# A change to a kernel

A Trainium2 kernel in raw Bass. Each change is traced through the code before it is run; then its result is given, and at the end why.

## The inputs

From the reference program:

~~~python
D_MODEL = 1024
BATCH = 1
SEQ = 1024
DEPTH = 1
DEC_BATCH = 1
DEC_SEQ = 256
PAST_LEN = 128
GRID_W = 64
WIN_H = 8
WIN_W = 16
NA_HEADS = 8
NA_HEAD_DIM = 64
D_NA = NA_HEADS * NA_HEAD_DIM
RWKV_HEADS = 8
RWKV_HEAD_DIM = 64
D_RWKV = RWKV_HEADS * RWKV_HEAD_DIM
DECAY_LORA = 64
ICLR_LORA = 64
GATE_LORA = 128
N_DIR = 2
D_FF = 4 * D_MODEL
N_BRANCH = 2
D_SHIFT = 3 * D_RWKV + N_DIR * DECAY_LORA + N_DIR * ICLR_LORA + GATE_LORA
D_IN = 3 * D_NA + D_SHIFT + N_BRANCH * D_MODEL
RMS_EPS = 1e-6
GN_EPS = 64e-5
kernel_name = 'hybrid_natten_rwkv7_encoder'
_drawn_inputs = setup_inputs
def setup_inputs(seed: int = 0) -> dict:
    key = jax.random.key(seed)
    ks = jax.random.split(key, 32)
    f32 = jnp.float32
    def nrm(k, shape, scale):
        return jax.random.normal(k, shape, f32) * scale
    return {
        'x_prompt': nrm(ks[0], (BATCH, SEQ, D_MODEL), 1.0),
        'x_sample': nrm(ks[1], (DEC_BATCH, DEC_SEQ, D_MODEL), 1.0),
        'w_in': nrm(ks[2], (DEPTH, D_MODEL, D_IN), D_MODEL ** -0.5),
        'b_gate': nrm(ks[3], (DEPTH, N_BRANCH * D_MODEL), 0.1),
        'rpb': nrm(ks[4], (DEPTH, NA_HEADS, 2 * WIN_H - 1, 2 * WIN_W - 1), 0.1),
        'mu_prev': jax.random.uniform(ks[5], (DEPTH, D_SHIFT), f32, 0.0, 0.5),
        'mu_next': jax.random.uniform(ks[6], (DEPTH, D_SHIFT), f32, 0.0, 0.5),
        'w0': jax.random.uniform(ks[7], (DEPTH, N_DIR, D_RWKV), f32, -6.0, -0.5),
        'w2': nrm(ks[8], (DEPTH, N_DIR, DECAY_LORA, D_RWKV), 0.1),
        'a0': nrm(ks[9], (DEPTH, N_DIR, D_RWKV), 0.1),
        'a2': nrm(ks[10], (DEPTH, N_DIR, ICLR_LORA, D_RWKV), 0.1),
        'g2': nrm(ks[11], (DEPTH, GATE_LORA, D_RWKV), GATE_LORA ** -0.5),
        'k_k': 0.85 + nrm(ks[12], (DEPTH, D_RWKV), 0.02),
        'k_a': 1.0 + nrm(ks[13], (DEPTH, D_RWKV), 0.02),
        'r_k': nrm(ks[14], (DEPTH, RWKV_HEADS, RWKV_HEAD_DIM), 0.1),
        'ln_w': 1.0 + nrm(ks[15], (DEPTH, D_RWKV), 0.02),
        'ln_b': nrm(ks[16], (DEPTH, D_RWKV), 0.02),
        'w_proj_a': nrm(ks[17], (DEPTH, D_NA, D_MODEL), D_NA ** -0.5),
        'w_proj_b': nrm(ks[18], (DEPTH, D_RWKV, D_MODEL), D_RWKV ** -0.5),
        'w_out': nrm(ks[19], (DEPTH, D_MODEL, D_MODEL), D_MODEL ** -0.5),
        'w_up': nrm(ks[20], (DEPTH, D_MODEL, D_FF), D_MODEL ** -0.5),
        'w_down': nrm(ks[21], (DEPTH, D_FF, D_MODEL), D_FF ** -0.5),
        'norm_pre_mix': 1.0 + nrm(ks[22], (DEPTH, D_MODEL), 0.02),
        'norm_post_mix': 1.0 + nrm(ks[23], (DEPTH, D_MODEL), 0.02),
        'norm_pre_ffn': 1.0 + nrm(ks[24], (DEPTH, D_MODEL), 0.02),
        'norm_post_ffn': 1.0 + nrm(ks[25], (DEPTH, D_MODEL), 0.02),
    }
def setup_inputs(seed=0):
    import zlib
    import numpy as np
    out = dict(_drawn_inputs(seed))
    spreads = {}
    factors = {'k_k': 10.674,
     'k_a': 3.349,
     'ln_w': 11.079,
     'ln_b': 12.224,
     'norm_post_mix': 10.631,
     'norm_pre_ffn': 39.087,
     'norm_post_ffn': 58.468,
     'rpb': 6.24}
    for name, (base, spread) in spreads.items():
        noise = np.random.default_rng([zlib.crc32(name.encode()), seed]).standard_normal(out[name].shape)
        drawn = base * np.exp(spread * noise) if base else spread * noise
        out[name] = __import__('jax').numpy.asarray(drawn.astype(out[name].dtype))
    for name, factor in factors.items():
        out[name] = (out[name] * factor).astype(out[name].dtype)
    return out
~~~

## The kernel

This version passes the check below. Parts that the changes do not touch are left out, as marked.

~~~python
import concourse.bass as bass
from concourse import mybir
from contextlib import ExitStack
F32 = mybir.dt.float32
ACT = mybir.ActivationFunctionType
ALU = mybir.AluOpType
AX = mybir.AxisListType
P = 128
D = 1024
KD = D // P
TP, TS = 1024, 256
T = TP + TS
NT = T // P
GROUPS = ((0, 512), (512, 512), (1024, 256))
NG = len(GROUPS)
GRID_W = 64
WIN_H, WIN_W = 8, 16
HD = 64
CT = 4
# ... lines 20 to 24 left out
C = 64
NC = T // C
NC_P = TP // C
BT = 256
NB = T // BT
NB_P = TP // BT
# ... lines 31 to 37 stand in the diff
PM_MUP, PM_MUN, PM_BG, PM_G1, PM_G2 = 0, 15, 30, 46, 54
PM_RK = 62
NPC = 9
PM_EPS = PM_RK + CT * NPC
PM_ZERO = PM_EPS + 3
PM_N = PM_ZERO + 1
(W0A, W0B, A0A, A0B, K_K, K_A, R_K, LN_W, LN_B, K_1A) = range(10)
CN_ID, CN_ONES, CN_MEAN = 0, 128, 256
CN_N = 384
# ... lines 47 to 53 stand in the diff
E_WL, E_AL, E_GL = 12, 13, 14
def bcast(ap, n):
    return ap.to_broadcast([ap.shape[0], n])
def split_tiles(ctx, nc, name, shape):
    return [ctx.enter_context(nc.sbuf_tensor(f"{name}{part}", shape, mybir.dt.float32r))[
        tuple(slice(None) for _ in shape)] for part in ("h", "l")]
class Steps:
    def __init__(self, eng, sem, base=0):
        self.eng, self.sem, self.base, self.n = eng, sem, base, 0
# ... lines 63 to 67 left out
def products(nc, out, stationary, moving, first, last):
    pairs = ((0, 0), (0, 1), (1, 0))
    for n, (a, b) in enumerate(pairs):
# ... lines 71 to 77 left out
def split_weights(pool, nc, zero, raw, parts, loaded, high_done, split, turn, n):
    pool.wait_ge(loaded, turn * 16 + 16)
    nc.gpsimd.tensor_tensor(parts[0], raw, zero_like(raw, zero), ALU.add).then_inc(high_done, 1)
    pool.wait_ge(high_done, n + 1)
    nc.gpsimd.tensor_tensor(parts[1], raw, parts[0].bitcast(F32), ALU.subtract).then_inc(split, 1)
def norm_to_channels(nc, x, params, ident, H):
    with ExitStack() as ctx:
        sb = lambda n, s: ctx.enter_context(nc.sbuf_tensor(n, s, F32))
        sem = lambda n: ctx.enter_context(nc.semaphore(n))
# ... lines 87 to 91 left out
        ps = [ctx.enter_context(nc.psum_tensor(f"n1_ps{j}", [P, D], F32)) for j in range(2)]
# ... lines 93 to 117 left out
        def _(dve):
            dve.sem_inc(xn_ready, 2)
            dve.sem_inc(h_ready, 2)
            def scale(n, j):
# ... lines 122 to 125 left out
                nc.vector.tensor_scalar(xn[j][:, :], xs[j][:, :], st[j][:, 2:3], None,
                                        ALU.mult).then_inc(xn_ready, 1)
            def split(n, j):
                dve.wait_ge(tr_ready, n + 3)
                nc.vector.tensor_tensor(
                    hb[:, :, :], ps[j][:, :].rearrange("p (k t) -> p k t", k=KD),
                    params[:, PM_G1:PM_G1 + KD].unsqueeze(2).to_broadcast([P, KD, P]),
                    ALU.mult).then_inc(h_ready, 1)
# ... lines 134 to 160 left out
def shifted_projection(nc, w_in, params, H, sT):
    with ExitStack() as ctx:
        sb = lambda n, s: ctx.enter_context(nc.sbuf_tensor(n, s, F32))
        sem = lambda n: ctx.enter_context(nc.semaphore(n))
# ... lines 165 to 169 left out
        ps = [ctx.enter_context(nc.psum_tensor(f"sp_ps{j}", [P, 1536], F32)) for j in range(2)]
# ... lines 171 to 196 left out
        def _(pe):
            pe.sem_inc(gemm, 2 * NG)
            def gemms(e, j, turn):
                pe.wait_ge(split, e + 3)
                for g, (t0, tn) in enumerate(GROUPS):
                    pe.wait_ge(raw_ready, e * NG + (g + 1))
                    for k in range(KD):
                        last = products(nc, ps[j][:, t0:t0 + tn], [a[:, k * P:(k + 1) * P] for a in wp[j]],
# ... lines 205 to 208 left out
        def _(act):
            act.sem_inc(raw_ready, 2 * NG)
            def evacuate(e, j, turn):
                act.wait_ge(shifted, e + 1)
                for g, (t0, tn) in enumerate(GROUPS):
                    act.wait_ge(gemm, e * NG + (2 * NG + g + 1))
                    nc.scalar.activation(raw[j][:, t0:t0 + tn], ps[j][:, t0:t0 + tn],
                                         ACT.Copy).then_inc(raw_ready, 1)
# ... lines 217 to 221 left out
        def _(dve):
# ... lines 223 to 226 left out
            nc.vector.tensor_scalar(c0[:, :], c0[:, :], -1.0, 1.0, ALU.mult, ALU.add).then_inc(c0_ready, 1)
            dve.wait_ge(c0_ready, 2)
            def shift(e, j, turn):
                dve.wait_ge(raw_ready, e * NG + 3 * NG)
                nc.vector.tensor_scalar(acc[j][:, :], raw[j][:, :], c0[:, bass.ds(e, 1)], None,
                                        ALU.mult).then_inc(own_scaled, 1)
                dve.wait_ge(own_scaled, e + 1)
                for lo, hi in ((1, TP), (TP + 1, T)):
                    nc.vector.scalar_tensor_tensor(
                        acc[j][:, lo:hi], raw[j][:, lo - 1:hi - 1],
                        params[:, bass.ds(e + PM_MUP, 1)], acc[j][:, lo:hi],
                        ALU.mult, ALU.add).then_inc(prev_added, 1)
                dve.wait_ge(prev_added, e * 2 + 2)
                for lo, hi in ((0, TP - 1), (TP, T - 1)):
                    nc.vector.scalar_tensor_tensor(
                        sT[:, bass.ds(e, 1), lo:hi], raw[j][:, lo + 1:hi + 1],
                        params[:, bass.ds(e + PM_MUN, 1)], acc[j][:, lo:hi], ALU.mult, ALU.add)
                nc.vector.tensor_copy(sT[:, bass.ds(e, 1), TP - 1:T:TS], acc[j][:, TP - 1:T:TS]
# ... lines 245 to 247 left out
def scan_mixer(nc, lora, params, cn_scan, ident, ones, mean, sT):
    with ExitStack() as ctx:
        sb = lambda n, s: ctx.enter_context(nc.sbuf_tensor(n, s, F32))
        sems = []
        def sem(n):
            sems.append(nc.alloc_semaphore("sc_" + n))
            return sems[-1]
        cs = sb("sc_cs", [P, CS_N])
# ... lines 256 to 262 stand in the diff
        wl = sb("sc_lora", [P, CT, 5, P])
        k1a, half_bias = sb("sc_k1a", [P, CT]), sb("sc_hb", [P, CT, 4])
        rk_ones = sb("sc_rk", [P, CT, P])
        norms = [sb(f"sc_n{n}", [2 * NT, P]) for n in range(2)]
        AR = [sb(f"sc_ar{n}", [P, 4, 2, BT]) for n in range(2)]
        edge = [sb(f"sc_edge{n}", [P, GR, 2]) for n in range(2)]
        lw, cum, neg, icl, fac = (sb(f"sc_{n}", [P, 2, BT]) for n in ("lw", "cum", "neg", "icl", "fac"))
        by_chunk = lambda ap: ap.rearrange("p (n t) -> p n t", t=C)
        kk = [sb(f"sc_kk{n}", [P, T]) for n in range(2)]
        kds = [sb(f"sc_kds{n}", [P, T]) for n in range(2)]
        y = [sb(f"sc_y{n}", [P, T]) for n in range(2)]
        nrm, std, bv = (sb(f"sc_{n}", [P, T]) for n in ("nrm", "std", "bv"))
# ... lines 275 to 292 stand in the diff
            sem("neg"), sem("exps"), sem("prep_own"), sem("arr"))
        gram, masked, ai_ready, y1_ready, tok_ps, tok_ready = (
            sem("gram"), sem("masked"), sem("ai"), sem("y1"), sem("tok_ps"), sem("tok"))
        x1_ps, x1_ready, q_ps, q_ready, xy_ps, xy_ready = (
            sem("x1_ps"), sem("x1"), sem("q_ps"), sem("q"), sem("xy_ps"), sem("xy"))
        p_ps, p_ready, u_ps, u_ready, s_ps, s_ready, y_ps, y_ready = (
            sem("p_ps"), sem("p"), sem("u_ps"), sem("u"), sem("s_ps"), sem("s"), sem("y_ps"), sem("y"))
        sqk_ready, ss_ps, nrm_ready, rn_ready, rows_ready, rnb_ps, kk_ready = (
            sem("sqk"), sem("ss_ps"), sem("nrm"), sem("rn"), sem("rows"), sem("rnb_ps"), sem("kk"))
        mean_ps, yc_ready, sqy_ready, var_ps, std_ready, rs_ready, rsb_ps, yn_ready = (
            sem("mean_ps"), sem("yc"), sem("sqy"), sem("var_ps"), sem("std"), sem("rs"),
            sem("rsb_ps"), sem("yn"))
        rk_ready, rkk_ready, bonus_ps, bv_ready, t_ready, gate_ps, out_ready = (
# ... lines 306 to 311 stand in the diff
            return slice(at, at + C)
        def tokens(i, u, g):
            at = (i if u == 0 else NB - 1 - i) * BT + chunk(u, g).start
            return slice(at, at + C)
# ... lines 316 to 324 left out
        def piece(p):
            return slice(GROUPS[p][0], GROUPS[p][0] + GROUPS[p][1])
# ... lines 327 to 331 left out
        def _(sp):
            for ct in range(CT):
                sp.dma_start(wl[:, ct, :, :], lora[ct, :, :, :]).then_inc(lora_in[ct], 16)
                if ct == 0:
                    sp.dma_start(cs[:, :], cn_scan).then_inc(cs_in, 16)
        @block.gpsimd
        def _(pool):
            own = Steps(pool, prep_own)
            def prepare(q):
# ... lines 341 to 343 left out
                pool.wait_ge(icl_ready, q + 1)
                if q:
                    pool.wait_ge(y1_ready, q * GR)
                nc.gpsimd.tensor_scalar(fac[:, :, :], icl[:, :, :], col(ct, K_A), k1a[:, ct:ct + 1],
                                        ALU.mult, ALU.add).then_inc(prep_own, 1)
                own.n += 1
# ... lines 350 to 352 left out
                pool.wait_ge(kk_ready, (ct + 1) * NG)
                nc.gpsimd.tensor_tensor(b, both_blocks(kk[ct % 2][:, :], i), icl[:, :, :], ALU.mult)
                own.wait()
                own.mark(nc.gpsimd.tensor_tensor(k, fac[:, :, :], both_blocks(raw_k, i), ALU.mult))
                own.wait()
                kd = kds[ct % 2]
                if 2 * i < NB - 1:
                    own.mark(nc.gpsimd.tensor_copy(both_blocks(kd[:, :], i), k))
                elif 2 * i == NB - 1:
                    own.mark(nc.gpsimd.tensor_tensor(kd[:, i * BT:(i + 1) * BT], k[:, 0, :], k[:, 1, :],
                                                     ALU.add))
                else:
                    own.mark(nc.gpsimd.tensor_tensor(both_blocks(kd[:, :], i), both_blocks(kd[:, :], i), k,
# ... lines 366 to 378 left out
                own.wait()
                nc.gpsimd.tensor_tensor(k, k, neg[:, :, :], ALU.mult).then_inc(arr_ready, 1)
# ... lines 381 to 392 left out
            pool.wait_ge(scaled, 2)
# ... lines 394 to 405 left out
        def _(pe):
            def lora_products(q, n, bank):
                ct, i = divmod(q, NB)
                pe.wait_ge(lora_in[ct], 16)
                if n:
                    pe.wait_ge(tw_ready, q + 1)
                elif q:
                    pe.wait_ge(ta_ready, q)
                slab = E_AL if n else E_WL
                for u in range(2):
                    at = (i if u == 0 else NB - 1 - i) * BT
                    last = nc.tensor.matmul(lora_out(u, bank), wl[heads[u], ct, 2 * n + u, :],
                                            sT[heads[u], slab, at:at + BT],
                                            start=True, stop=True)
                last.then_inc(za_ps if n else zw_ps, 1)
            def gram_products(q, g):
# ... lines 422 to 426 left out
                for u in range(2):
                    for m, lhs in enumerate((2, 3)):
                        for rows in heads:
# ... lines 430 to 433 left out
            def by_token(q, g):
# ... lines 435 to 439 left out
                for u in range(2):
                    for rows in heads:
                        nc.tensor.matmul(tok_out[rows, u, 0:C], x[rows, 2, u, chunk(u, g)],
                                         neg_eye[rows, :], start=True, stop=True)
                    for rows in heads:
                        nc.tensor.matmul(tok_out[rows, u, C:2 * C], x[rows, 3, u, chunk(u, g)],
                                         eye[rows, :], start=True, stop=True)
                    for rows in heads:
                        last = nc.tensor.matmul(tok_out[rows, u, 2 * C:3 * C],
                                                sT[rows, ct + 2 * CT, tokens(i, u, g)],
                                                eye[rows, :], start=True, stop=True)
                last.then_inc(tok_ps, 1)
            def turn(q, g):
                n = q * GR + g
                pe.wait_ge(y1_ready, n + 1)
# ... lines 455 to 462 stand in the diff
                n = q * GR + g
                if l == 0:
                    pe.wait_ge(x1_ready, n + 1)
# ... lines 466 to 485 stand in the diff
                pe.wait_ge(tok_ready, n + 1)
                if n:
                    pe.wait_ge(s_ready, n)
                for u in range(2):
                    new = fresh(i, u, g)
                    for rows in heads:
                        last = nc.tensor.matmul(p_out[rows, u, :], GM[g][rows, u, 2, :], TK[g][rows, u, 2, :],
                                                start=True, stop=new)
                    if not new:
                        for rows in heads:
# ... lines 496 to 498 left out
            def solved(q, g):
                n = q * GR + g
                pe.wait_ge(xy_ready, (q * LEVELS + LEVELS - 1) * GR + g + 1)
                pe.wait_ge(p_ready, n + 1)
                for u in range(2):
                    for rows in heads:
                        last = nc.tensor.matmul(u_out[rows, u, :], XY[g][rows, 1, u, :], PT[g][rows, u, :],
                                                start=True, stop=True)
                last.then_inc(u_ps, 1)
            def state_out(q, g):
                i, n = q % NB, q * GR + g
                pe.wait_ge(u_ready, n + 1)
                for u in range(2):
                    new = fresh(i, u, g)
                    if not new:
                        for rows in heads:
                            nc.tensor.matmul(s_out[rows, u, :], eye[rows, :], S[n % 2][rows, u, :],
                                             start=True, stop=False)
                    for rows in heads:
                        nc.tensor.matmul(s_out[rows, u, :], TK[g][rows, u, 1, :], TK[g][rows, u, 2, :],
                                         start=new, stop=False)
                    for rows in heads:
# ... lines 521 to 523 left out
            def outputs(q, g):
                i, n = q % NB, q * GR + g
                for u in range(2):
                    new = fresh(i, u, g)
                    for rows in heads:
                        nc.tensor.matmul(q_out[g][rows, u, :], TK[g][rows, u, 2, :], GM[g][rows, u, 3, :],
                                         start=True, stop=False)
                    if not new:
                        for rows in heads:
                            nc.tensor.matmul(q_out[g][rows, u, :], S[n % 2][rows, u, :],
                                             AR[q % 2][rows, 1, u, chunk(u, g)], start=False, stop=False)
                    for rows in heads:
                        last = nc.tensor.matmul(q_out[g][rows, u, :], UT[g][rows, u, :], GM[g][rows, u, 1, :],
# ... lines 537 to 552 left out
            def side(ct, i, l):
# ... lines 554 to 583 left out
                if i == 3 and ct + 1 < CT and p is not None:
                    if p == 0:
                        pe.wait_ge(rn_ready, ct + 2)
                    else:
                        pe.wait_ge(kk_ready, (ct + 1) * NG + 1)
# ... lines 589 to 608 left out
            def side_clear(ct, i, n):
# ... lines 610 to 615 left out
                if i == 3 and ct + 1 < CT:
                    pe.wait_ge(kk_ready, (ct + 1) * NG + n)
# ... lines 618 to 620 left out
            pe.wait_ge(cs_in, 16)
# ... lines 622 to 627 left out
                back(p, norms[0], p, rnb_ps)
            pe.wait_ge(nrm_ready, 1)
            for g in range(GR):
                gram_products(0, g)
# ... lines 632 to 638 stand in the diff
                ct, i = divmod(q, NB)
                more, ahead = q + 1 < STEPS, q + 2 < STEPS
                if 0 < q < STEPS - 1:
                    pe.wait_ge(ta_ready, q + 2)
                for g in range(GR):
                    turn(q, g)
                for l in range(LEVELS):
# ... lines 646 to 656 left out
                level_xy(q, LEVELS - 1, 2)
                level_xy(q, LEVELS - 1, 3)
# ... lines 659 to 702 left out
        def _(act):
# ... lines 704 to 728 left out
            def k_norm(ct, bank):
                act.wait_ge(ss_ps, ct + 1)
                nc.scalar.activation(norms[0][:, :], ps[0:2 * NT, bank, 0:P], ACT.Sqrt,
                                     bias=params[0:2 * NT, PM_EPS + 2:PM_EPS + 3]).then_inc(nrm_ready, 1)
            def y_std(ct, bank):
                act.wait_ge(var_ps, ct + 1)
                nc.scalar.activation(norms[1][:, :], ps[0:2 * NT, bank, 0:P], ACT.Sqrt, scale=1.0 / HD,
                                     bias=params[0:2 * NT, PM_EPS + 1:PM_EPS + 2]).then_inc(std_ready, 1)
            def token_copy(q, g):
                n = q * GR + g
                act.wait_ge(tok_ps, n + 1)
                nc.scalar.activation(TK[g][:, :, :, :].rearrange("p u n t -> p u (n t)"), tok_out, ACT.Copy
# ... lines 741 to 744 left out
            act.wait_ge(scaled, 2)
# ... lines 746 to 757 left out
            decays(1, 0)
            decays(1, 1)
            for q in range(STEPS):
                ct, i = divmod(q, NB)
# ... lines 762 to 777 stand in the diff
                        if i == 0 and g == 3 and ct > 0 and l in (2, 4):
                            y_square(ct - 1, l - 2)
                        if i == 1 and l == 2 and g == 0 and ct > 0:
                            y_std(ct - 1, GRAM_BANK)
                        if i == 1 and l == 2 and g == 0 and ct + 1 < CT:
                            k_norm(ct + 1, TOK_BANK)
                for g in range(GR):
                    n = q * GR + g
                    act.wait_ge(p_ps, n + 1)
                    nc.scalar.activation(PT[g][:, :, :], p_out, ACT.Copy).then_inc(p_ready, 1)
                    act.wait_ge(u_ps, n + 1)
                    nc.scalar.activation(UT[g][:, :, :], u_out, ACT.Copy).then_inc(u_ready, 1)
# ... lines 790 to 809 left out
        def _(dve):
            def half(q, n):
                buf = icl if n else lw
                dve.wait_ge(ta_ready if n else tw_ready, q + 1)
                nc.vector.tensor_scalar(buf[:, :, :], buf[:, :, :], 0.5, 0.5, ALU.mult, ALU.add
                                        ).then_inc(icl_ready if n else lw_ready, 1)
            def cumulate(q, u):
                way = slice(None) if u == 0 else slice(None, None, -1)
                dve.wait_ge(lw_ready, q + 1)
                nc.vector.tensor_tensor_scan(cum[:, u, way], reset, lw[:, u, way], 0.0,
                                             ALU.mult, ALU.add).then_inc(cum_ready, 1)
            def mask(q, g):
                n = q * GR + g
                dve.wait_ge(gram, n + 1)
                nc.vector.tensor_tensor(GM[g][:, :, :, :].rearrange("p u n t -> p (u n t)"),
                                        ps[:, GRAM_BANK, :], gmask, ALU.mult).then_inc(masked, 1)
                dve.wait_ge(masked, n + 1)
                nc.vector.tensor_tensor(AI[g][:, :, :], GM[g][:, :, 0, :],
                                        eye.unsqueeze(1).to_broadcast([P, 2, C]), ALU.add
                                        ).then_inc(ai_ready, 1)
                dve.wait_ge(ai_ready, n + 1)
                nc.vector.tensor_tensor(XY[g][:, 1, :, :], AI[g][:, :, :], first, ALU.mult
# ... lines 832 to 835 left out
            def unit_k(ct, p, bank):
                dve.wait_ge(rnb_ps, ct * NG + (p if ct == 0 else (0, 2, 1)[p]) + 1)
                nc.vector.scalar_tensor_tensor(kk[ct % 2][:, piece(p)], sT[:, ct + CT, piece(p)], col(ct, K_K),
                                               ps[:, bank, 0:GROUPS[p][1]], ALU.mult, ALU.mult
                                               ).then_inc(kk_ready, 1)
# ... lines 841 to 846 left out
            def bonus_out(ct, p, bank):
                dve.wait_ge(bonus_ps, ct * NG + turn_of(ct, p) + 1)
                nc.vector.tensor_tensor(bv[:, piece(p)], sT[:, ct + 2 * CT, piece(p)],
                                        ps[:, bank, 0:GROUPS[p][1]], ALU.mult).then_inc(bv_ready, 1)
            def centre(ct, p, bank):
                yt = y[ct % 2]
                dve.wait_ge(mean_ps, ct * NG + turn_of(ct, p) + 1)
                nc.vector.tensor_tensor(yt[:, piece(p)], yt[:, piece(p)], ps[:, bank, 0:GROUPS[p][1]],
                                        ALU.subtract).then_inc(yc_ready, 1)
            def gated(ct, p, bank):
                dve.wait_ge(t_ready, ct + 1)
                dve.wait_ge(gate_ps, ct * NG + turn_of(ct, p) + 1)
                nc.vector.scalar_tensor_tensor(sT[:, ct, piece(p)], y[ct % 2][:, piece(p)], col(ct, LN_B),
                                               ps[:, bank, 0:GROUPS[p][1]], ALU.add, ALU.mult
# ... lines 861 to 891 left out
            nc.vector.tensor_scalar(half_bias[:, :, :], per_pair[:, :, 0:4], 0.5, None, ALU.mult
                                    ).then_inc(scaled, 1)
            nc.vector.tensor_scalar(k1a[:, :], per_pair[:, :, K_A], -1.0, 1.0, ALU.mult, ALU.add
                                    ).then_inc(scaled, 1)
            inverse(nrm_ready, 0, norms[0], rn_ready)
            half(0, 0)
            for ct in range(CT):
                nc.vector.tensor_scalar(rk_ones[:, ct, :], ones, col(ct, R_K), None, ALU.mult
                                        ).then_inc(rk_ready, 1)
            dve.wait_ge(cs_in, 16)
            cumulate(0, 0)
            cumulate(0, 1)
# ... lines 904 to 909 stand in the diff
            cumulate(1, 0)
            cumulate(1, 1)
            half(1, 1)
            for q in range(STEPS):
                ct, i = divmod(q, NB)
                more, ahead = q + 1 < STEPS, q + 2 < STEPS
                for l in range(LEVELS):
# ... lines 917 to 925 stand in the diff
                    if more and g:
                        mask(q + 1, g - 1)
                    at = i * GR + g
                    if g == 0:
                        side_late(ct, i)
                    dve.wait_ge(s_ps, n + 1)
                    nc.vector.tensor_tensor(S[(n + 1) % 2][:, :, :], s_out,
                                            edge[q % 2][:, g, :].unsqueeze(2).to_broadcast([P, 2, C]),
                                            ALU.mult).then_inc(s_ready, 1)
                    dve.wait_ge(y_ps, n + 1)
                    chunks = y[ct % 2][:, :].rearrange("p (n t) -> p n t", t=C)
                    if 2 * at < NC:
                        nc.vector.tensor_copy(chunks[:, at:NC - at:NC - 1 - 2 * at, :], q_out[g]
                                              ).then_inc(y_ready, 1)
                    else:
# ... lines 941 to 943 left out
                        nc.vector.tensor_tensor(pair, pair, q_out[g], ALU.add).then_inc(y_ready, 1)
# ... lines 945 to 966 left out
def attention_projection(nc, params, w_in, w_v, v_dram, H, qk, rpb, cm, bias):
    E_QK, HV, NDR = 2 * CT, 256, 2 * WIN_H - 1
    with ExitStack() as ctx:
        zero = params[:, PM_ZERO:PM_ZERO + 1]
        sb = lambda n, s: ctx.enter_context(nc.sbuf_tensor(n, s, F32))
        sem = lambda n: ctx.enter_context(nc.semaphore("ap_" + n))
# ... lines 973 to 976 left out
        ps = [ctx.enter_context(nc.psum_tensor(f"ap_ps{j}", [P, 1536], F32)) for j in range(2)]
# ... lines 978 to 1040 left out
        def _(act):
# ... lines 1042 to 1052 left out
            with act.Fori(0, E_QK // 2) as i:
                for j in range(2):
                    e = i * 2 + j
                    for g, (t0, tn) in enumerate(GROUPS):
                        act.wait_ge(gemm, e * NG + (2 * NG + g + 1))
                        nc.scalar.activation(qk[:, bass.ds(e, 1), t0:t0 + tn], ps[j][:, t0:t0 + tn],
                                             ACT.Copy).then_inc(qk_ready, 1)
            act.wait_ge(qk_ready, E_QK * NG + 2 * NG)
        @block.vector
        def _(dve):
# ... lines 1063 to 1070 left out
            nc.vector.scalar_tensor_tensor(
                flat, flat, HD ** 0.5, cms[:, :].unsqueeze(1).to_broadcast([P, CT * NDR, GRID_W]),
                ALU.mult, ALU.add).then_inc(bias_ready, 1)
            dve.wait_ge(bias_ready, 1)
def attention(nc, bias, v_dram, oa_dram, ident, qk, oT):
    ROWS = []
    for base, tokens in ((0, TP), (TP, TS)):
        rows = tokens // GRID_W
# ... lines 1079 to 1086 left out
    heads = [slice(h * HD, (h + 1) * HD) for h in range(2)]
    with ExitStack() as ctx:
        sb = lambda n, s: ctx.enter_context(nc.sbuf_tensor(n, s, F32))
        sem = lambda n: ctx.enter_context(nc.semaphore("at_" + n))
# ... lines 1091 to 1099 left out
        q_ready, scores, biased, exped, summed, normed = (
# ... lines 1101 to 1118 left out
        def _(pool):
            with pool.Fori(0, CT) as p:
                for r, (q0, k0, nk, dr) in enumerate(ROWS):
                    n, j = p * NR + r, r % 2
                    pool.wait_ge(scores, n + 1)
                    nc.gpsimd.tensor_copy(qb[j][:, ::-1], qk[:, bass.ds(p, 1), q0:q0 + GRID_W]
                                          ).then_inc(q_ready, 1)
        @block.tensor
        def _(pe):
# ... lines 1128 to 1130 left out
            for p in range(CT):
                for step in range(NR + 3):
                    if step < NR:
                        q0, k0, nk, dr = ROWS[step]
                        n, j = p * NR + step, step % 2
                        pe.wait_ge(q_ready, n + 1)
# ... lines 1137 to 1186 left out
        def _(dve):
            dve.sem_inc(biased, 2)
            dve.sem_inc(o_ready, 2)
            for p in range(CT):
                for step in range(NR + 3):
# ... lines 1192 to 1205 left out
                    if 1 <= step <= NR:
# ... lines 1207 to 1209 left out
                        nc.vector.tensor_scalar(pr[b][:, 0:nk], pr[b][:, 0:nk], st[b][:, 3:4], None,
                                                ALU.mult).then_inc(normed, 1)
                    if step >= 3:
# ... lines 1213 to 1215 left out
                        nc.vector.tensor_scalar(oT[:, bass.ds(p, 1), q0:q0 + GRID_W],
                                                o_ps[j][:, GRID_W - 1::-1], 1.0, None,
                                                ALU.mult).then_inc(o_ready, 1)
            dve.wait_ge(o_ready, CT * NR + 2)
def gate_projection(nc, w_in, params, H, g_dram):
    E_G = 2 * KD
    with ExitStack() as ctx:
        zero = params[:, PM_ZERO:PM_ZERO + 1]
        sb = lambda n, s: ctx.enter_context(nc.sbuf_tensor(n, s, F32))
        sem = lambda n: ctx.enter_context(nc.semaphore("gp_" + n))
# ... lines 1226 to 1228 left out
        ps = [ctx.enter_context(nc.psum_tensor(f"gp_ps{j}", [P, 1536], F32)) for j in range(2)]
# ... lines 1230 to 1284 left out
def merge_branches(nc, w_proj, g_dram, oa_dram, obT, m_dram):
    with ExitStack() as ctx:
        sb = lambda n, s: ctx.enter_context(nc.sbuf_tensor(n, s, F32))
        sem = lambda n: ctx.enter_context(nc.semaphore("mb_" + n))
# ... lines 1289 to 1292 left out
        ps = [ctx.enter_context(nc.psum_tensor(f"mb_ps{j}", [P, 2, 512], F32)) for j in range(4)]
        oa_in, gated, proj, gemm, parts, merged, stored = (
            sem("oa_in"), sem("gated"), sem("proj"), sem("gemm"), sem("parts"), sem("merged"),
# ... lines 1296 to 1321 left out
        def _(pe):
            pe.wait_ge(oa_in, 16)
            with pe.Fori(0, KD // 2) as i:
                for j in range(2):
                    pe.wait_ge(w_ld[j], i * 16 + 16)
                    for g, (t0, tn) in enumerate(GROUPS):
                        u, b = (i * 2 + j) * NG + g, (j * NG + g) % 2
                        pe.wait_ge(parts, u + 1)
# ... lines 1330 to 1343 left out
        def _(dve):
            dve.sem_inc(parts, 2)
            dve.sem_inc(merged, 2 * NG)
            with dve.Fori(0, KD // 2) as i:
                for j in range(2):
# ... lines 1349 to 1351 left out
                    for g, (t0, tn) in enumerate(GROUPS):
# ... lines 1353 to 1355 left out
                        nc.vector.tensor_tensor(both, both, ps[b][:, :, 0:tn], ALU.mult).then_inc(parts, 1)
                        dve.wait_ge(parts, u + 3)
                        nc.vector.tensor_tensor(mo[j][:, t0:t0 + tn], gate[j][:, 0, t0:t0 + tn],
                                                gate[j][:, 1, t0:t0 + tn], ALU.add).then_inc(merged, 1)
def output_projection(nc, x, w_out, gains, params, ident, m_dram, x1_dram, H):
    with ExitStack() as ctx:
        zero = params[:, PM_ZERO:PM_ZERO + 1]
        sb = lambda n, s: ctx.enter_context(nc.sbuf_tensor(n, s, F32))
        sem = lambda n: ctx.enter_context(nc.semaphore("op_" + n))
# ... lines 1365 to 1378 left out
        x_out = [sem(f"x_out{j}") for j in range(2)]
# ... lines 1380 to 1389 left out
        g_in, staged, gemm, sq1, rms1, inv1, scaled, x1_ready = (
            sem("g_in"), sem("staged"), sem("gemm"), sem("sq1"), sem("rms1"),
            sem("inv1"), sem("scaled"), sem("x1"))
# ... lines 1393 to 1398 left out
        def _(sp):
# ... lines 1400 to 1406 left out
            with sp.Fori(0, NT // 2) as i:
                for j in range(2):
# ... lines 1409 to 1411 left out
                    sp.wait_ge(x1_ready, n + 1)
                    sp.dma_start(xs[j][:, :], xr[n, :, :]).then_inc(x_in[j], 16)
        @block.gpsimd
        def _(pool):
# ... lines 1416 to 1423 left out
            def store(n, j, i):
                pool.wait_ge(x1_ready, n + 3)
                pool.dma_start(x1r[bass.ds(n, 1), :, :].rearrange("o p d -> (o p) d"), xo[j][:, :]
                               ).then_inc(x_out[j], 16)
                pool.wait_ge(x_out[j], i * 16 + 16)
# ... lines 1429 to 1438 left out
        def _(pe):
# ... lines 1440 to 1443 left out
            def project(n, j):
                pe.wait_ge(staged, n + 3)
                pe.wait_ge(scaled, n + 1)
# ... lines 1447 to 1468 left out
        def _(act):
            with act.Fori(0, NT // 2) as i:
                for j in range(2):
# ... lines 1472 to 1479 left out
                    act.wait_ge(x1_ready, n + 3)
# ... lines 1481 to 1486 left out
        def _(dve):
# ... lines 1488 to 1497 left out
            def finish(n, j):
                dve.wait_ge(turned, n + 3)
                nc.vector.tensor_tensor(
                    hb[:, :, :], pt[j][:, :].rearrange("p (k t) -> p k t", k=KD),
                    params[:, PM_G2:PM_G2 + KD].unsqueeze(2).to_broadcast([P, KD, P]),
                    ALU.mult).then_inc(h_ready, 1)
# ... lines 1504 to 1510 left out
            with dve.Fori(0, NT // 2) as i:
                for j in range(2):
# ... lines 1513 to 1518 left out
                    nc.vector.scalar_tensor_tensor(yb[j][:, :], pg[j][:, :], s[:, 2:3], gain[:, :],
                                                   ALU.mult, ALU.mult).then_inc(scaled, 1)
                    dve.wait_ge(scaled, n + 3)
                    dve.wait_ge(x_in[j], i * 16 + 16)
                    dve.wait_ge(stored, n + 1)
                    nc.vector.tensor_tensor(xo[j][:, :], yb[j][:, :], xs[j][:, :], ALU.add
                                            ).then_inc(x1_ready, 1)
# ... lines 1526 to 1532 left out
def feed_forward(nc, params, w_up, w_down, gains, H, f, x1_dram, out):
    with ExitStack() as ctx:
        zero = params[:, PM_ZERO:PM_ZERO + 1]
        sb = lambda n, s: ctx.enter_context(nc.sbuf_tensor(n, s, F32))
        sem = lambda n: ctx.enter_context(nc.semaphore("ff_" + n))
# ... lines 1538 to 1549 left out
        high_done, split, up, relu, squared, g_high, g_ready, zeroed, down, added = (
            sem("high"), sem("split"), sem("up"), sem("relu"), sem("squared"), sem("g_high"),
            sem("g"), sem("zeroed"), sem("down"), sem("added"))
        gain_in, f_squared, rms, inv, scaled, summed = (
            sem("gain_in"), sem("f_squared"), sem("rms"), sem("inv"), sem("scaled"), sem("summed"))
# ... lines 1555 to 1586 left out
        def _(pool):
# ... lines 1588 to 1603 left out
            for n in range(NT):
                pool.wait_ge(scaled, n + 1)
# ... lines 1606 to 1636 left out
        def _(act):
# ... lines 1638 to 1657 left out
            for n in range(NT):
                s = st[n % 2]
                act.wait_ge(added, LAST * ND + (2 * n + 2 + 4))
                if n >= 2:
                    act.wait_ge(scaled, n - 1)
# ... lines 1663 to 1668 left out
        def _(dve):
            dve.sem_inc(added, 4)
            dve.sem_inc(squared, 2)
            nc.vector.memset(f, 0.0).then_inc(zeroed, 1)
            dve.wait_ge(zeroed, 1)
            def square(g):
                for u in range(NU + 1):
                    if u < NU:
# ... lines 1677 to 1680 left out
                        nc.vector.tensor_tensor(sq[u % 2][:, 0:tn], rl[u % 2][:, 0:tn],
                                                rl[u % 2][:, 0:tn], ALU.mult).then_inc(squared, 1)
# ... lines 1683 to 1698 left out
            def scale(n):
# ... lines 1700 to 1703 left out
                nc.vector.scalar_tensor_tensor(f[:, n, :], f[:, n, :], s[:, 2:3], gain[:, :],
                                               ALU.mult, ALU.mult).then_inc(scaled, 1)
# ... lines 1706 to 1714 left out
def encoder(nc, a, out):
    dram = lambda n, s: nc.dram_tensor(n, s, F32).ap()
    v_dram, oa_dram, x1_dram = dram("v_dram", [T, 512]), dram("oa_dram", [P, CT, T]), dram("x1_dram", [T, D])
    g_dram, m_dram = dram("g_dram", [2 * KD, P, T]), dram("m_dram", [KD, P, T])
    with ExitStack() as ctx:
        sb = lambda n, s: ctx.enter_context(nc.sbuf_tensor(n, s, F32))
# ... lines 1721 to 1728 left out
        with nc.sbuf_tensor("sT", [P, E_SH, T], F32) as sT:
            with ExitStack() as up:
                H = split_tiles(up, nc, "h1", [P, KD, T])
# ... lines 1732 to 1738 left out
            scan_mixer(nc, a["lora"], params, a["cs"], ident, ones, mean, sT)
            merge_branches(nc, a["w_proj"], g_dram, oa_dram, sT[:, 0:CT, :], m_dram)
        with ExitStack() as up:
            H = split_tiles(up, nc, "h2", [P, KD, T])
# ... lines 1743 to 1745 left out
def host_constants():
    import numpy as np
    eye = np.eye(P, dtype=np.float32)
    heads = np.kron(np.eye(2, dtype=np.float32), np.ones((HD, HD), np.float32))
    cn = np.concatenate([eye, heads, heads / HD], axis=1)
    reset = np.ones(BT, np.float32)
    reset[::C] = 0
    one = np.eye(C, dtype=np.float32)
    i = np.arange(C)
    s, t = i[:, None], i[None, :]
    before = [s < t, s > t]
    joins = lambda d, b: ((s // b == t // b) & (s // (b // 2) != t // (b // 2)) & before[d]).astype(np.float32)
    parts = [np.broadcast_to(reset, (C, BT))]
    for d in range(2):
        strict, incl = before[d].astype(np.float32), (before[d] | (s == t)).astype(np.float32)
# ... lines 1761 to 1767 stand in the diff
    cs = np.concatenate([np.tile(np.concatenate(parts, axis=1), (2, 1)), at], axis=1).astype(np.float32)
    c = np.arange(GRID_W)
    start = np.clip(c - WIN_W // 2, 0, GRID_W - WIN_W)
    ok = (c[None, :] >= start[:, None]) & (c[None, :] < start[:, None] + WIN_W)
    cm = np.tile(np.where(ok, 0.0, NEG).astype(np.float32)[::-1], (2, 1))
    return cn.astype(np.float32), np.ascontiguousarray(cs), np.ascontiguousarray(cm)
def host_layout(a):
    import numpy as np
    col = lambda v: np.asarray(v).reshape(-1, P).T
    slabs = lambda w: np.ascontiguousarray(
        w.reshape(w.shape[0] // P, P, w.shape[1] // P, P).transpose(2, 1, 0, 3)
        .reshape(w.shape[1] // P, P, w.shape[0]))
    rows = lambda w: np.ascontiguousarray(
        w.reshape(w.shape[0] // P, P, w.shape[1]).transpose(1, 0, 2))
    w_in = a["w_in"][0]
    per_pair = np.stack([col(a["w0"][0][0]), col(a["w0"][0][1]), col(a["a0"][0][0]), col(a["a0"][0][1]),
                         col(a["k_k"][0]), col(a["k_a"][0]), col(a["r_k"][0]), col(a["ln_w"][0]),
                         col(a["ln_b"][0])], axis=2).reshape(P, CT * NPC)
    eps = np.tile(np.array([[RMS_EPS, GN_EPS, KK_EPS, 0.0]], np.float32), (P, 1))
    params = np.concatenate([col(a["mu_prev"][0]), col(a["mu_next"][0]), col(a["b_gate"][0]),
                             col(a["norm_pre_mix"][0]), col(a["norm_pre_ffn"][0]), per_pair, eps], axis=1)
    w2, a2, g2 = (a[n][0].reshape(P, CT, P).transpose(1, 0, 2) for n in ("w2", "a2", "g2"))
    lora = np.zeros((CT, P, 5, P), np.float32)
    for d in range(2):
        half = slice(d * HD, (d + 1) * HD)
# ... lines 1793 to 1797 left out
    rp = np.zeros((8, 2 * WIN_H - 1, 2 * GRID_W - 1), np.float32)
    rp[:, :, GRID_W - WIN_W:GRID_W + WIN_W - 1] = a["rpb"][0]
    cn, cs, cm = host_constants()
    return {
        "x": np.concatenate([a["x_prompt"][0], a["x_sample"][0]], axis=0),
        "w_in": win_t, "w_v": w_v,
        "w_proj": np.concatenate([slabs(a["w_proj_a"][0]), slabs(a["w_proj_b"][0])], axis=2),
# ... lines 1805 to 1807 left out
        "gains": np.stack([a["norm_post_mix"][0], a["norm_post_ffn"][0]]),
        "rpb": rp, "cn": cn, "cs": cs, "cm": cm,
    }
def kernel(**inputs):
    import numpy as np
    from concourse import bacc
    from concourse.bass_utils import run_bass_kernel_spmd
    laid = {n: np.ascontiguousarray(v) for n, v in
            host_layout({n: np.asarray(v) for n, v in inputs.items()}).items()}
# ... lines 1817 to 1819 left out
    out = nc.dram_tensor("out", [T, D], F32, kind="ExternalOutput").ap()
# ... lines 1821 to 1823 left out
~~~

## The check

Each version is built for the chip and then run in the instruction-level simulator with its race detector on. The run must end, and the outputs must be finite and agree with the reference within bounds. A version can fail by a data race, a semaphore race, a deadlock, NaN or inf, wrong values, a read of memory that it has not written, or a refusal by the build. The simulator fills memory that was never written with NaN and refuses most reads of bytes that still belong to an earlier tile.

## Change 1, to the kernel above

~~~diff
--- before.py
+++ after.py
@@ -31,7 +31,9 @@
 GR = BT // C
 STEPS = CT * NB
 GRAM_BANK, TOK_BANK, STATE_BANK, LORA_BANK = 4, 5, 6, 7
+Q = C // 2
 LEVELS = 5
+LAST_LEVEL = LEVELS - 1
 DECAY = -0.6065306597126334
 RMS_EPS, GN_EPS, KK_EPS = 1e-6, 64e-5, 1e-12
 NEG = -1e30
@@ -47,7 +49,7 @@
 CS_G = BT
 CS_F = CS_G + 2 * 4 * C
 CS_L = CS_F + 2 * C
-CS_I = CS_L + LEVELS * 2 * C
+CS_I = CS_L + LAST_LEVEL * 2 * Q + 2 * C
 CS_W = CS_I + 2 * C
 CS_N = CS_W + 2 * (2 * NT - 1)
 E_B0, E_G0 = 12, 27
@@ -256,7 +258,8 @@
         reset = cs[:, 0:BT]
         gmask = cs[:, CS_G:CS_G + 2 * 4 * C]
         first = cs[:, CS_F:CS_F + 2 * C].rearrange("p (u t) -> p u t", u=2)
-        joins = cs[:, CS_L:CS_L + LEVELS * 2 * C].rearrange("p (l t) -> p l t", l=LEVELS)
+        joins = cs[:, CS_L:CS_L + LAST_LEVEL * 2 * Q].rearrange("p (l t) -> p l t", l=LAST_LEVEL)
+        joins_last = cs[:, CS_L + LAST_LEVEL * 2 * Q:CS_L + LAST_LEVEL * 2 * Q + 2 * C]
         eye, neg_eye = cs[:, CS_I:CS_I + C], cs[:, CS_I + C:CS_I + 2 * C]
         heads_at = lambda n: cs[:, CS_W + 2 * (NT - 1 - n):CS_W + 2 * (NT - 1 - n) + 2 * NT]
         by_row = sb("sc_row", [2 * NT, T])
@@ -275,18 +278,20 @@
         GM = [sb(f"sc_gm{g}", [P, 2, 4, C]) for g in range(GR)]
         TK = [sb(f"sc_tk{g}", [P, 2, 3, C]) for g in range(GR)]
         XY = [sb(f"sc_xy{g}", [P, 2, 2, C]) for g in range(GR)]
+        XYQ = [sb(f"sc_xyq{g}", [P, 2, 2, Q]) for g in range(GR)]
         AI, Q1, PT, UT = ([sb(f"sc_{n}{g}", [P, 2, C]) for g in range(GR)]
                           for n in ("ai", "q", "pt", "ut"))
         S = [sb(f"sc_s{n}", [P, 2, C]) for n in range(2)]
         ps = ctx.enter_context(nc.psum_tensor("sc_ps", [P, 8, 512], F32))
         units = lambda b, lo, n: ps[:, b, lo:lo + 2 * n].rearrange("p (u t) -> p u t", u=2)
         q_out = [units(g, 0, C) for g in range(GR)]
-        x_out = [units(g, 2 * C, C) for g in range(GR)]
-        y_out = [units(g, 4 * C, C) for g in range(GR)]
+        qq_out = [units(g, 0, Q) for g in range(GR)]
+        xq_out, yq_out = ([units(g, 2 * C + n * 2 * Q, Q) for g in range(GR)] for n in range(2))
+        x_out, y_out = ([units(g, 4 * C + n * 2 * C, C) for g in range(GR)] for n in range(2))
         gram_out, tok_out = units(GRAM_BANK, 0, 4 * C), units(TOK_BANK, 0, 3 * C)
         p_out, u_out, s_out = (units(STATE_BANK, n * 2 * C, C) for n in range(3))
         lora_out = lambda u, bank: ps[:, bank if u else LORA_BANK, 0:BT]
-        cs_in, lora_in, scaled = sem("cs_in"), [sem(f"lora_in{c}") for c in range(CT)], sem("scaled")
+        cs_in, zeroed, lora_in, scaled = sem("cs_in"), sem("zeroed"), [sem(f"lora_in{c}") for c in range(CT)], sem("scaled")
         zw_ps, za_ps, tw_ready, ta_ready, lw_ready, icl_ready, cum_ready = (
             sem("zw_ps"), sem("za_ps"), sem("tw"), sem("ta"), sem("lw"), sem("icl"), sem("cum"))
         neg_ready, exps_ready, prep_own, arr_ready = (
@@ -306,6 +311,7 @@
             sem("rk"), sem("rkk"), sem("bonus_ps"), sem("bv"), sem("t"), sem("gate_ps"), sem("out"))
         block = ctx.enter_context(nc.Block())
         heads = (slice(0, HD), slice(HD, P))
+        strips = [(slice(s * Q, (s + 1) * Q), slice(s % 2 * Q, (s % 2 + 1) * Q)) for s in range(4)]
         col = lambda ct, n: params[:, PM_RK + ct * NPC + n:PM_RK + ct * NPC + n + 1]
         def chunk(u, g):
             at = (g if u == 0 else GR - 1 - g) * C
@@ -455,8 +461,8 @@
                 if q:
                     pe.wait_ge(y_ready, n - GR + 1)
                 for u in range(2):
-                    for rows in heads:
-                        last = nc.tensor.matmul(x_out[g][rows, u, :], XY[g][rows, 1, u, :], eye[rows, :],
+                    for rows, own in strips:
+                        last = nc.tensor.matmul(xq_out[g][rows, u, :], XY[g][rows, 1, u, own], eye[rows, own],
                                                 start=True, stop=True)
                 last.then_inc(x1_ps, 1)
             def level_q(q, l, g):
@@ -466,20 +472,29 @@
                 else:
                     pe.wait_ge(xy_ready, (q * LEVELS + l - 1) * GR + g + 1)
                 for u in range(2):
-                    for rows in heads:
-                        last = nc.tensor.matmul(q_out[g][rows, u, :], AI[g][rows, u, :], XY[g][rows, 0, u, :],
-                                                start=True, stop=True)
+                    if l < LAST_LEVEL:
+                        for rows, own in strips:
+                            last = nc.tensor.matmul(qq_out[g][rows, u, :], AI[g][rows, u, own],
+                                                    XYQ[g][rows, 0, u, :], start=True, stop=True)
+                    else:
+                        for rows in heads:
+                            last = nc.tensor.matmul(q_out[g][rows, u, :], AI[g][rows, u, :], XY[g][rows, 0, u, :],
+                                                    start=True, stop=True)
                 last.then_inc(q_ps, 1)
             def level_xy(q, l, g):
                 pe.wait_ge(q_ready, (q * LEVELS + l) * GR + g + 1)
                 for u in range(2):
-                    if l < LEVELS - 1:
+                    if l == LAST_LEVEL:
                         for rows in heads:
-                            nc.tensor.matmul(x_out[g][rows, u, :], XY[g][rows, 1, u, :], Q1[g][rows, u, :],
-                                             start=True, stop=True)
-                    for rows in heads:
-                        last = nc.tensor.matmul(y_out[g][rows, u, :], Q1[g][rows, u, :], XY[g][rows, 1, u, :],
-                                                start=True, stop=True)
+                            last = nc.tensor.matmul(q_out[g][rows, u, :], Q1[g][rows, u, :], XY[g][rows, 1, u, :],
+                                                    start=True, stop=True)
+                        continue
+                    for n, (small, wide) in enumerate(((xq_out[g], x_out[g]), (yq_out[g], y_out[g]))):
+                        for rows, own in strips:
+                            y1 = XY[g][rows, 1, u, own] if l == 0 else XYQ[g][rows, 1, u, :]
+                            q1 = Q1[g][rows, u, 0:Q]
+                            out = wide[rows, u, own] if l == LAST_LEVEL - 1 else small[rows, u, :]
+                            last = nc.tensor.matmul(out, *((q1, y1) if n else (y1, q1)), start=True, stop=True)
                 last.then_inc(xy_ps, 1)
             def state_in(q, g):
                 i, n = q % NB, q * GR + g
@@ -632,7 +647,7 @@
                 by_token(0, g)
             lora_products(1, 0, 3)
             lora_products(1, 1, 3)
-            pe.wait_ge(kk_ready, NG)
+            pe.wait_ge(zeroed, 1)
             pe.wait_ge(rk_ready, CT)
             pe.wait_ge(ta_ready, 2)
             for q in range(STEPS):
@@ -762,16 +777,20 @@
                 more, ahead = q + 1 < STEPS, q + 2 < STEPS
                 for g in range(GR):
                     act.wait_ge(x1_ps, q * GR + g + 1)
-                    nc.scalar.activation(XY[g][:, 0, :, :], x_out[g], ACT.Copy).then_inc(x1_ready, 1)
+                    nc.scalar.activation(XYQ[g][:, 0, :, :], xq_out[g], ACT.Copy).then_inc(x1_ready, 1)
                 for l in range(LEVELS):
                     for g in range(GR):
                         act.wait_ge(xy_ps, (q * LEVELS + l) * GR + g + 1)
-                        if l < LEVELS - 1:
+                        if l < LAST_LEVEL - 1:
+                            nc.scalar.activation(
+                                XYQ[g][:, :, :, :].rearrange("p n u t -> p (n u t)"),
+                                ps[:, g, 2 * C:4 * C], ACT.Copy).then_inc(xy_ready, 1)
+                        elif l < LAST_LEVEL:
                             nc.scalar.activation(
                                 XY[g][:, :, :, :].rearrange("p n u t -> p (n u t)"),
-                                ps[:, g, 2 * C:6 * C], ACT.Copy).then_inc(xy_ready, 1)
+                                ps[:, g, 4 * C:8 * C], ACT.Copy).then_inc(xy_ready, 1)
                         else:
-                            nc.scalar.activation(XY[g][:, 1, :, :], y_out[g], ACT.Copy
+                            nc.scalar.activation(XY[g][:, 1, :, :], q_out[g], ACT.Copy
                                                  ).then_inc(xy_ready, 1)
                         if i == 0 and 1 <= l <= NG and g == 1 and ct + 1 < CT:
                             k_square(ct + 1, l - 1)
@@ -904,6 +923,8 @@
             half(0, 1)
             for p in range(NG):
                 unit_k(0, p, p)
+            dve.wait_ge(kk_ready, NG)
+            nc.vector.memset(ps[:, 0:GR, 4 * C:8 * C], 0.0).then_inc(zeroed, 1)
             for g in range(GR):
                 mask(0, g)
             half(1, 0)
@@ -917,9 +938,14 @@
                     for g in range(GR):
                         nth = (q * LEVELS + l) * GR + g + 1
                         dve.wait_ge(q_ps, nth)
-                        nc.vector.tensor_tensor(Q1[g][:, :, :].rearrange("p u t -> p (u t)"),
-                                                ps[:, g, 0:2 * C], joins[:, l, :], ALU.mult
-                                                ).then_inc(q_ready, 1)
+                        if l < LAST_LEVEL:
+                            nc.vector.tensor_tensor(Q1[g][:, :, 0:Q], qq_out[g],
+                                                    joins[:, l, :].rearrange("p (u t) -> p u t", u=2), ALU.mult
+                                                    ).then_inc(q_ready, 1)
+                        else:
+                            nc.vector.tensor_tensor(Q1[g][:, :, :].rearrange("p u t -> p (u t)"),
+                                                    ps[:, g, 0:2 * C], joins_last, ALU.mult
+                                                    ).then_inc(q_ready, 1)
                         side(ct, i, l, g)
                 for g in range(GR):
                     n = q * GR + g
@@ -1761,7 +1787,8 @@
         parts += [-strict, -incl, strict, incl]
     parts += [joins(d, 2) + one for d in range(2)]
     for l in range(LEVELS):
-        parts += [joins(d, 4 << l).T + one for d in range(2)]
+        size = Q if l < LAST_LEVEL else C
+        parts += [np.tile((joins(d, 4 << l).T + one)[0:size, 0:size], (C // size, 1)) for d in range(2)]
     parts += [one, -one]
     at = np.zeros((P, 2 * (2 * NT - 1)), np.float32)
     at[:, 2 * (NT - 1):2 * NT] = heads[:, 0:P:HD]
~~~

### Trace

1. Hunks in order.
 - Constants: `Q = 32`, `LAST_LEVEL = 4`; `CS_I` moves.
 - Tables: `joins` becomes four slices of 64 columns, plus `joins_last` of 128.
 - Buffers: `XYQ` is added. PSUM views in bank g become `qq_out` 0:64, `xq_out` 128:192, `yq_out` 192:256, `x_out` 256:384, `y_out` 384:512. Semaphore `zeroed` is new.
 - `strips`: four 32-row groups.
 - PE: `turn`, `level_q` and `level_xy` use 32×32 products for levels 0 to 3; the last level's result goes to `q_out`.
 - PE prologue: the wait on `kk_ready` becomes a wait on `zeroed`.
 - ACT: copies go to `XYQ`, to `XY` at level 3, and from `q_out` at level 4.
 - DVE: a memset of `ps[:, 0:GR, 4 * C:8 * C]`, and a narrow `Q1` for levels below 4.
 - Host: tables cut to 32 columns for levels 0 to 3.

2. Do the table and its constants agree? Host: per level 0 to 3, two directions of width 32 give 64 columns, four times is 256; level 4 gives 128. `CS_I = CS_L + 4*64 + 128` matches. `np.tile(..., (C // size, 1))` makes 64×32, and the outer tile makes 128 rows. Block sizes 4, 8, 16 and 32 all divide 32, so the second diagonal 32-block carries the same pattern as the first. `joins[:, l, :]` split as (u t) with t = 32 gives direction 0, then direction 1. Consistent.

3. Is the strip arithmetic the old one restricted to diagonal blocks? For s = 3, rows are 96:128 and own is 32:64. `turn` computes `XY[rows,1,u,own]` transposed times `eye[rows, own]`; rows 96:128 of the tiled identity at columns 32:64 are a 32-identity. `level_q` is AI^T X with `AI[g][rows, u, own]`, the diagonal block; X is block diagonal at these sizes, so nothing else contributes under the mask. `level_xy`: n = 0 gives (y1, q1), which is Y^T Q1, the old x. n = 1 gives (q1, y1), which is Q1^T Y, the old y. Level 3 joins 16-blocks into 32-blocks; level 4 joins 32 into 64 over full heads. Values agree.

4. Are the operands legal? K = M = 32 at partitions 0, 32, 64 and 96: the Trainium skill's TensorE page allows tile positions at all four and reports sixteen concurrent 32×32 tiles. Row tiles s write quadrant s, each its own; the PSUM page's measured collision needs one bank and one quadrant. Its quoted tiling guide also warns about different row tiles in one bank, but the measured result is per quadrant. Some doubt stays on partition 96 with the builder; no printed line refuses it.

5. First trip, q = 0, g = 0. x1: `XYQ[g][:, 0]` takes `xq_out`, [P, 2, 32] on both sides. Level 0 reads Y as `XY[g][rows, 1, u, own]`, so the unwritten `XYQ[:, 1]` is not touched. After level 0, the ACT copy moves `ps[:, g, 128:256]` in order n, u, t: x at 128 + 32u, y at 192 + 32u, matching the `XYQ` layout, both written. Level 1 then reads `XYQ[.,1]`. Written before read.

6. Level 3 writes only `wide[rows, u, own]`, yet ACT copies 256:512 whole. Who writes the off-diagonal 32-blocks? `nc.vector.memset(ps[:, 0:GR, 4 * C:8 * C], 0.0)` writes zeros, and `pe.wait_ge(zeroed, 1)` stands before the first `turn`. `start=True` clears bits over the bank, not data, per the PSUM page, so zeros survive. The old code already read x elements after a later `start=True` in the same bank.

7. Does anything later dirty 256:512 of banks 0 to 3? `lora_out` covers only `0:BT`, that is 0:256. `q_out` is 0:128, the small outputs 128:256. The `unit_k(0, p, p)` pieces reach column 511 of banks 0 to 1, but `dve.wait_ge(kk_ready, NG)` puts the memset after them. Banks of the side products sit in left-out lines; printed uses name `GRAM_BANK` and `TOK_BANK`. Not decidable further.

8. Can the memset meet PE in bank 3? `lora_products(1, 0, 3)` and `lora_products(1, 1, 3)` precede the `zeroed` wait. That looks like a bank conflict. But before them, PE issues `gram_products(0, g)` for four g, all through `GRAM_BANK`; `gram_products(0, 1)` overwrites what `mask(0, 0)` reads. The wait itself is in left-out lines 422 to 426; ordering that reuse demands one. `mask(0, 0)` comes after the memset on DVE, a strict FIFO by the TensorE page, so `masked` = 1 follows the memset. The lora writes to bank 3 then come later. For q = 0, ACT's lora reads are finished: `half(0, 0)` and `half(0, 1)` wait on `tw_ready` and `ta_ready` before the memset. Hence no conflict follows from the printed order.

9. Does the replaced wait lose an ordering or make a cycle? `zeroed` is incremented after `kk_ready` ≥ 3, so PE still learns that `unit_k` ended. The memset needs `rnb_ps` work, which PE issues earlier; `gram` needs `arr_ready`, which Pool reaches from `kk_ready`. No cycle. `zeroed` has one increment and one wait.

10. Last level: `level_xy` at l = 4 writes `q_out[g]` after `q_ready` (q·5+4)·4+g+1, so DVE has read q. ACT copies it to `XY[g][:, 1]`; `solved` waits for `xy_ready` of that number, and `outputs` needs `UT`, thus comes later than that copy. The next `turn` waits `y_ready`. `last` is set before `continue`, and each call increments `xy_ps` once, as before.

11. Reuse of `XYQ` in a middle trip: the copy after level l waits `xy_ps`, which follows every PE read of that level; the x1 copy of q + 1 waits `x1_ps`, later in PE order. `Q1` columns 32:64 hold stale data at levels below 4, but `q1` takes `0:Q`; level 4 writes all 64. The `XY` copy at level 3 reads 256 columns into 256.

12. Space: `XYQ` adds 2048 bytes and `cs` drops 1024. The printed buffers of `scan_mixer` with `sT` at 15 slabs come to 203560 bytes, about 205500 with `params` and constants, against about 208 KiB usable. More than 5 KiB remains; encoder lines 1721 to 1728 are not shown.

13. DVE legality: the narrow product has one PSUM input and SBUF output, shapes [P, 2, 32]; the memset writes fp32 into PSUM.

14. Weighing: the arithmetic, layouts and waits close. The riskiest new access is the whole-width level 3 copy from 256:512; the memset with `pe.wait_ge(zeroed, 1)` closes it. The remaining doubts are unseen side banks and the builder's view of partition 96. The forecast is that the version should pass.

Verdict before the run: it passes the check (chance of passing: 80 in 100).

### Result

The version passed the check.

## Why change 1 passed

A near version failed with a data race:

~~~text
RaceCondition: Single-core race (core 0)
WRITE(sc_ps) without proper synchronization with prior op READ(sc_ps) which is DVE instruction #623, but this WRITE is only synchronized with DVE instructions through #622.
[cut]
~~~

From that version to this one:

~~~diff
--- before.py
+++ after.py
@@ -924,5 +924,5 @@
             for p in range(NG):
                 unit_k(0, p, p)
-            dve.wait_ge(icl_ready, 1)
+            dve.wait_ge(kk_ready, NG)
             nc.vector.memset(ps[:, 0:GR, 4 * C:8 * C], 0.0).then_inc(zeroed, 1)
             for g in range(GR):
~~~

The easiest place to break is the prologue, where DVE clears columns 256:512 of banks 0 to 3 just after reading banks 0 to 2. `unit_k(0, p, p)` reads `ps[:, bank, 0:GROUPS[p][1]]`, which is columns 0:512 of banks 0 and 1 and 0:256 of bank 2. The added `nc.vector.memset(ps[:, 0:GR, 4 * C:8 * C], 0.0)` overwrites the upper half of the first two. Both run on DVE, but the checker counts only a semaphore wait or an explicit drain as order between these two.

`dve.wait_ge(kk_ready, NG)` is met only once all three reads have finished.

In the near version the wait is `dve.wait_ge(icl_ready, 1)`. `half(0, 1)` raises that semaphore, and it is issued immediately before the three `unit_k` calls. The message fits: the write knows DVE through #622, likely `half(0, 1)`, while #623 is likely `unit_k(0, 0, 0)`, and the write is likely the memset. The message names `sc_ps`, the kind of each access, DVE and the two ids, but no code line and no columns.

The deciding rule comes from the message: a DVE write must be ordered by synchronization after an earlier DVE instruction's read of the same bytes. The Trainium skill's VectorE page agrees in spirit, since it does not treat the engine's drain as a fence for same-engine read-after-write; for a write after a read it does not say.

The zeros then last: `start=True` clears bits, not data, and `pe.wait_ge(zeroed, 1)` precedes the first `turn`.

The trace in hindsight. The forecast was right. Step 7 decided it: it named the `unit_k` reads up to column 511 of banks 0 to 1 and the wait that puts the memset after them. Steps 6 and 9 closed the zeros and their consumers. The tables, the 203560 bytes, the 2048 and 1024 byte changes and the 205500 total recount.

Step 8 rested on left-out lines 422 to 426 for the wait inside `gram_products`, and step 9 took `arr_ready` for `gram` from the same unseen lines. Step 7 left the side banks open.

The pass settles, for the checker and build, the unseen side banks, the bank 3 lora products and the products at partition 96. Concurrent row tiles in one bank on a chip stay open: not run.

To carry over. When a change clears part of a PSUM bank on an engine that has just read that bank, check that a wait or an explicit drain before the clear covers those reads, and that the wait is not one already met by an instruction of the same engine issued before those reads.
